# A change to a kernel

A Trainium2 kernel in raw Bass. Each change is traced through the code before it is run; then its result is given, and at the end why.

## The inputs

From the reference program:

~~~python
D_MODEL = 1024
BATCH = 1
SEQ = 256
DEPTH = 1
CHUNK = 64
N_HEADS_A = 4
HEAD_DIM_A = 64
WIDTH_A = N_HEADS_A * 2 * HEAD_DIM_A
Q_BLOCK = 128
N_HEADS_B = 8
HEAD_DIM_B = 64
WIDTH_B = N_HEADS_B * HEAD_DIM_B
N_PREV_CHUNKS = 8
REL_CLIP = 128
IN_COLS = 3 * WIDTH_A + 3 * WIDTH_B + 2 * D_MODEL
N_EXPERTS = 32
TOP_K = 4
D_FF = 1024
SWIGLU_ALPHA = 1.702
SWIGLU_LIMIT = 7.0
EXPERT_BLOCK = 128
DEEPNORM_ALPHA = (2 * DEPTH) ** 0.25
DEEPNORM_BETA = (8 * DEPTH) ** -0.25
LN_EPS = 1e-5
DEPTH_2 = 2
CONV_DIM = D_MODEL // 2
CONV_WIDTH = 3
HG_HEADS = 4
HG_DK = 128
HG_DV = (D_MODEL // 2) // HG_HEADS
HG_FDIM = HG_HEADS * HG_DK
HG_WIDTH = HG_HEADS * HG_DV
SB_HEADS = 16
SB_HEAD_DIM = D_MODEL // SB_HEADS
SB_WIDTH = SB_HEADS * SB_HEAD_DIM
D_FF_2 = 4 * D_MODEL
N_EVEN = (DEPTH_2 + 1) // 2
N_ODD = DEPTH_2 // 2
AB_IN = 3 * CONV_DIM + 2 * HG_FDIM + 2 * HG_WIDTH
AB_MIX = CONV_DIM + HG_WIDTH
EPS = 1e-6
_drawn_inputs = setup_inputs
def setup_inputs(seed=0):
    out = dict(first_inputs(seed))
    for name, value in second_inputs(seed + 1).items():
        if name != "x":
            out[name + "_2"] = value
    return out
def setup_inputs(seed=0):
    import zlib
    import numpy as np
    out = dict(_drawn_inputs(seed))
    spreads = {}
    factors = {'b_gate': 8.0,
     'lambda_q1': 24.707,
     'lambda_k1': 3.845,
     'lambda_q2': 4.682,
     'lambda_k2': 6.963,
     'subln_w': 5.234,
     'rel_bias': 8.0,
     'w_branch_b': 2.9,
     'b_router': 8.0,
     'b_exp_in': 8.0,
     'b_exp_out': 8.0,
     'norm_mix_2': 4.687,
     'norm_mlp_2': 23.16,
     'hg_norm_2': 64.0,
     'lb_logits_2': 7.597,
     'q_norm_2': 200.0,
     'k_norm_2': 200.0,
     'w_qkv_2': 8.0,
     'w_out_c_2': 8.0}
    for name, (base, spread) in spreads.items():
        noise = np.random.default_rng([zlib.crc32(name.encode()), seed]).standard_normal(out[name].shape)
        drawn = base * np.exp(spread * noise) if base else spread * noise
        out[name] = __import__('jax').numpy.asarray(drawn.astype(out[name].dtype))
    for name, factor in factors.items():
        out[name] = (out[name] * factor).astype(out[name].dtype)
    return out
~~~

## The kernel

This version passes the check below. Parts that the changes do not touch are left out, as marked.

~~~python
import math
from contextlib import ExitStack
import concourse.bass as bass
import concourse.mybir as mybir
F32 = mybir.dt.float32
F32R = mybir.dt.float32r
I32 = mybir.dt.int32
ALU = mybir.AluOpType
ACT = mybir.ActivationFunctionType
AX = mybir.AxisListType.X
ds = bass.ds
P = 128
D = 1024
S = 256
TT = S // P
KT = D // P
COLS = 512
CK = 4
RING = 4
# ... lines 20 to 23 left out
EPS_RMS = 1e-6
SCALE = 64 ** -0.5
HA, DA = 4, 64
HB = 8
# ... lines 28 to 32 left out
TOPK = 4
# ... lines 34 to 37 left out
        self.nc, self.ctx, self.dram = nc, ctx, dram
# ... lines 39 to 41 left out
    def sb(self, name, shape, dt=F32, ctx=None):
        return (ctx or self.ctx).enter_context(self.nc.sbuf_tensor(name, shape, dt))
    def sem(self, name):
        return self.ctx.enter_context(self.nc.semaphore(name))
# ... lines 46 to 49 left out
        self.used = c.sem(name + "used")
# ... lines 51 to 82 left out
def make(nc, ctx, dram):
    c = Core(nc, ctx, dram)
    c.ident = c.sb("ident", [P, P])
# ... lines 86 to 93 left out
    c.rv = c.sb("rv", [P, TT])
    c.rs = c.sb("rs", [P, TT])
    c.spill = c.sb("spill", [1, PASSES * E + 1], I32)
    c.psum = ctx.enter_context(nc.psum_tensor("banks", [P, 8, COLS], F32))
    c.bank = [c.psum[:, b, :] for b in range(8)]
# ... lines 99 to 101 left out
    c.used = c.sem("used")
    c.rv_ready = c.sem("rv_ready")
    c.rs_ready = c.sem("rs_ready")
    c.turned = c.sem("turned")
    c.xh_ready = c.sem("xh_ready")
    c.xl_ready = c.sem("xl_ready")
# ... lines 108 to 114 left out
    c.mod_loaded = c.sem("mod_loaded")
# ... lines 116 to 121 left out
def load_chunk(c, sp, n, slot, src, whole=False):
    if not isinstance(n, int) or n >= RING:
        sp.wait_ge(c.used if whole else c.low_ready, n - RING + 1)
    sp.dma_start(c.raw[:, slot], src).then_inc(c.arrived[slot], 16)
def split_high(c, act, n, lap, slot):
    act.wait_ge(c.arrived[slot], lap * 16)
    if not isinstance(n, int) or n >= RING:
        act.wait_ge(c.used, n - RING + 1)
    act.activation(c.wh[:, slot], c.raw[:, slot], ACT.Copy).then_inc(c.high_ready, 1)
# ... lines 131 to 134 left out
def multiply_last(c, pe, n, slot, k0, banks, xh=None, xl=None, long=False):
    xh, xl = xh or c.xth, xl or c.xtl
    pe.wait_ge(c.low_ready, n + 1)
    for m in range(len(banks)):
        toks = slice(m * P, m * P + P)
        for k in range(CK):
            for j, (x, w) in enumerate(((xh, c.wh), (xh, c.wl), (xl, c.wh))):
                mm = pe.matmul(banks[m][:, :], x[:, k0 + k, toks], w[:, slot, k], start=False,
                               stop=k == CK - 1 and j == 2, skip_group_check=long)
# ... lines 144 to 153 stand in the diff
                mm = pe.matmul(banks[m][:, :], x[:, k0 + k, toks], w[:, slot, k],
# ... lines 155 to 164 stand in the diff
            for j, (w, x) in enumerate(((c.wh, xh), (c.wh, xl), (c.wl, xh))):
                mm = pe.matmul(out, w[:, slot, k, cols], x[:, k0 + k, :],
                               start=first and k == 0 and j == 0 and b % 2 == 0,
                               stop=last and k == CK - 1 and j == 2, skip_group_check=True)
    mm.then_inc(c.used, 1)
def linked(c, dve, ins):
    c.chain += 1
    ins.then_inc(c.vec_step, 1)
    dve.wait_ge(c.vec_step, c.chain)
def root_act(c, act, v):
    act.wait_ge(c.rv_ready, v + 1)
    act.activation(c.rs[:, :], c.rv[:, :], ACT.Sqrt).then_inc(c.rs_ready, 1)
def layer_norm_dve(c, dve, v, x, gain, shift):
# ... lines 178 to 185 left out
    dve.reciprocal(c.rv[:, :], c.rv[:, :]).then_inc(c.rv_ready, 1)
    for m in range(TT):
        last = dve.scalar_tensor_tensor(x[:, m], x[:, m], c.mv[:, m, 0:1], gain, ALU.subtract, ALU.mult)
    linked(c, dve, last)
    dve.wait_ge(c.rs_ready, v + 1)
    for m in range(TT):
        last = dve.scalar_tensor_tensor(x[:, m], x[:, m], c.rs[:, m:m + 1], shift, ALU.mult, ALU.add)
    linked(c, dve, last)
def turn_pe(c, pe, v, x, banks, kt=KT):
    for k in range(kt):
# ... lines 196 to 198 left out
        if k % 2:
            t.then_inc(c.turned, 1)
def turn_act(c, act, v, banks, kt=KT, at=0):
    for b in range(kt // 2):
        act.wait_ge(c.turned, v + b + 1)
        act.activation(c.xth[:, at + 2 * b:at + 2 * b + 2, :], banks[b][:, :].rearrange("p (k s) -> p k s", k=2),
                       ACT.Copy).then_inc(c.xh_ready, 1)
def turn_dve(c, dve, v, banks, kt=KT, at=0):
    for b in range(kt // 2):
        dve.wait_ge(c.xh_ready, v + b + 1)
        part = slice(at + 2 * b, at + 2 * b + 2)
# ... lines 210 to 217 left out
        self.layer, self.first, self.count, self.bank = layer, first, count, bank
        self.chunks = PANEL * count
        self.W = c.chunk
        c.parts += 1
        self.stored = 16 * c.parts
# ... lines 223 to 265 left out
def mod_keep_dve(c, dve, part, n):
    dve.wait_ge(c.mod_turned, n + 1)
    blocks = COLS // P
    cols = c.mod_cols[:, part.layer, part.first * blocks:(part.first + part.count) * blocks]
    dve.tensor_copy(cols.rearrange("p (j b) -> p b j", b=blocks),
                    c.bank[part.bank][:, 0:blocks * part.count].rearrange("p (b j) -> p b j", b=blocks)
                    ).then_inc(c.mod_kept, 1)
# ... lines 273 to 281 left out
def phase_in(c):
    nc, d = c.nc, c.dram
    W = c.chunk
    panels = 10
    after = panels * 2
# ... lines 287 to 303 left out
    evacuated = c.sem("in_evacuated")
# ... lines 305 to 307 left out
    with ExitStack() as local, nc.Block() as block:
# ... lines 309 to 316 left out
        def _(sp):
            for m in range(TT):
                sp.dma_start(c.x[:, m], d["x"][0, m * P:m * P + P, :]).then_inc(x_loaded, 16)
            for n in range(LOADED):
                load_chunk(c, sp, W + n, n % RING, rows_cols(w_in, n % 2 * 512, n // 2 * COLS))
            with sp.Fori(0, 3) as i:
                for j in range(4):
                    load_chunk(c, sp, i * 4 + (W + LOADED + j), (LOADED + j) % RING,
                               rows_cols(w_in, j % 2 * 512, i * (2 * COLS) + (3 + j // 2) * COLS))
            for n in range(18, after):
                load_chunk(c, sp, W + n, n % RING, rows_cols(w_in, n % 2 * 512, n // 2 * COLS))
            for n in range(after, after + RING):
                load_chunk(c, sp, W + n, n % RING, ada_source(c, 0, n - after))
# ... lines 330 to 373 left out
        def _(act):
            act.dma_start(gain[:, :], d["ln_in_g"].partition_broadcast(P)).then_inc(norm_loaded, 16)
            act.dma_start(shift[:, :], d["ln_in_b"].partition_broadcast(P)).then_inc(norm_loaded, 16)
            act.dma_start(c.gates[:, TT - 1, :], d["b_gate"][0].partition_broadcast(P)).then_inc(gate_loaded, 16)
            act.dma_start(rel_wide[:, S - 1 - CLIP:S + CLIP], d["rel_bias"][0]).then_inc(bias_loaded, 16)
            for j, name in enumerate(("lambda_q1", "lambda_k1", "lambda_q2", "lambda_k2")):
                act.dma_start(c.lam_in[:, j // 2, j % 2, :], d[name][0].partition_broadcast(P)
                              ).then_inc(c.small_loaded, 16)
            act.dma_start(c.subln[:, :], d["subln_w"][0].partition_broadcast(P)).then_inc(c.small_loaded, 16)
            root_act(c, act, 0)
            for n in range(AHEAD):
                split_high(c, act, W + n, 1, n)
            turn_act(c, act, 0, c.bank)
            for n in range(AHEAD, after):
                split_high(c, act, W + n, (W + n) // RING + 1, n % RING)
        @block.vector
        def _(dve):
# ... lines 391 to 397 left out
            for p in range(panels):
# ... lines 399 to 401 left out
                banks = c.bank[p % 2 * 2:p % 2 * 2 + 2]
# ... lines 403 to 420 left out
        def _(pe):
            pe.wait_ge(ident_step, 2)
            pe.wait_ge(normed, 1)
            turn_pe(c, pe, 0, c.x, c.bank)
            turned_all(c, pe, 0)
            for p in range(panels):
                if p >= 2:
                    pe.wait_ge(evacuated, p - 1)
                for h in range(2):
                    n = 2 * p + h
                    (multiply_cols if kinds[p] == "T" else multiply_rows)(
                        c, pe, W + n, n % RING, h * CK, c.bank[p % 2 * 2:p % 2 * 2 + 2], h == 0, h == 1)
    c.chunk += after
FIRST_MOD = 10
ATTENDED = 2 * HA + HB
def phase_attend(c):
# ... lines 437 to 441 left out
    scored = c.unit_scored = c.sem("scored")
# ... lines 443 to 458 left out
    with ExitStack() as local, nc.Block() as block:
# ... lines 460 to 469 left out
        ss = c.sb("ss", [P, TT, HA], ctx=local)
        cv, sig = c.stats[:, 0].rearrange("p a b -> p (a b)")[:, 0:KT], c.stats[:, 1].rearrange("p a b -> p (a b)")[:, 0:KT]
        part = ModPart(c, 0, 0, FIRST_MOD, 7, at[0:FIRST_MOD, 0, :], a[:, 0].rearrange("p j s -> p (j s)"), "mod0a_")
        W, after = part.W, part.chunks
        EXTRA = after - units
        @block.gpsimd
        def _(pool):
            pool.memset(c.silu[:, :, :], 0.0).then_inc(silu_zero, 1)
        @block.sync
        def _(sp):
            wa, wb = d["w_branch_a"][0], d["w_branch_b"][0]
            for n in range(RING, after):
                load_chunk(c, sp, W + n, n % RING, ada_source(c, 0, n), True)
            for n in range(after, after + 4):
                load_chunk(c, sp, W + n, n % RING, rows_cols((wa, wb)[n % 2], 0, (n - after) // 2 * COLS), True)
            for n in range(after + 4, after + LOADED):
                load_chunk(c, sp, W + n, n % RING, rows_cols(d["w_out"][0], n % 2 * 512, 0))
            sp.wait_ge(c.mod_stored, part.stored)
# ... lines 488 to 542 left out
        def _(act):
# ... lines 544 to 553 left out
            def exps(u):
                act.wait_ge(maxed, u + 1)
                for j in range(2):
                    x = act.activation(e[:, u % 2, j], s[:, u % 2, j], ACT.Exp, bias=nmax[:, u % 2, j:j + 1],
                                       accum_out=total[:, u % 2, j:j + 1])
# ... lines 559 to 666 left out
def phase_merge(c):
    nc, d = c.nc, c.dram
    W = c.chunk
    after = 8
# ... lines 671 to 678 left out
    h_ready = c.sem("h_ready")
# ... lines 680 to 687 left out
    with ExitStack() as local, nc.Block() as block:
# ... lines 689 to 697 left out
        before = c.sb("before", [P, P], ctx=local)
# ... lines 699 to 704 left out
        gate = c.sb("gate", [P, TT, TOPK], ctx=local)
# ... lines 706 to 709 left out
        part = ModPart(c, 0, FIRST_MOD, rest, 3, gb[0:rest, 0, :], gb[:, 1, :], "mod0b_")
# ... lines 711 to 741 left out
        def _(pool):
            pool.memset(ones[:, :], 1.0).then_inc(tri_step, 1)
            pool.wait_ge(tri_step, 1)
            pool.affine_select(out=before[:, :], in_=ones[:, :], compare_op=ALU.is_gt, fill=0.0, base=0,
                               pattern=[[1, P]], channel_multiplier=-1).then_inc(tri_step, 1)
            pool.wait_ge(tri_step, 2)
            pool.iota(number[:, :], pattern=[[1, E]], base=0, channel_multiplier=0,
                      allow_small_or_imprecise_dtypes=True).then_inc(tri_step, 1)
            pool.iota(c.slot_number[:, :], pattern=[[0, 2], [1, CAP]], base=0, channel_multiplier=0,
                      allow_small_or_imprecise_dtypes=True).then_inc(tri_step, 1)
# ... lines 752 to 779 left out
        def _(dve):
            dve.wait_ge(c.gated, 1)
            for p in range(2):
# ... lines 783 to 785 left out
                cols = slice(p * COLS, p * COLS + COLS)
# ... lines 787 to 794 left out
            for p in range(2):
# ... lines 796 to 798 left out
                cols = slice(p * COLS, p * COLS + COLS)
# ... lines 800 to 918 left out
        def sem(signal):
            return c.sem("item_" + signal)
# ... lines 921 to 929 left out
        self.turned = sem("turned")
# ... lines 931 to 953 left out
        bank = c.bank[hid_banks(c, par) + g]
# ... lines 955 to 1036 left out
def swiglu_dve(c, st, dve, it, seq, par, expert, free):
# ... lines 1038 to 1044 left out
    turned = c.psum[:, b0:b0 + 2, :].rearrange("p b (j x) -> p (b j) x", j=CK)
# ... lines 1046 to 1068 left out
def first_chunks():
    turn = [(layer, 2 - layer, which) for layer, which in order_of(True)]
    return ([(1, 0, k) for k in range(FIRST)] + turn)[:EXPERT_SLOTS]
def phase_experts(c):
    nc, d = c.nc, c.dram
    W = c.chunk
# ... lines 1075 to 1091 left out
    def slot(u, j):
# ... lines 1093 to 1104 left out
    with ExitStack() as local, nc.Block() as block:
# ... lines 1106 to 1108 left out
        def _(sp):
            def turn(seq, lap, u, more, later):
# ... lines 1111 to 1127 left out
        def _(act):
# ... lines 1129 to 1135 left out
            def turn(seq, lap, u, more, later):
# ... lines 1137 to 1145 left out
        def _(dve):
# ... lines 1147 to 1149 left out
            def turn(seq, lap, u, more, later):
# ... lines 1151 to 1163 left out
        def _(pe):
# ... lines 1165 to 1183 left out
            def turn(seq, lap, u, more, later):
# ... lines 1185 to 1204 left out
def spill_bodies(c):
# ... lines 1206 to 1255 left out
    def spill_pe(pe):
        pe.sem_inc(st.used, SPILL_SLOTS)
# ... lines 1258 to 1270 left out
D2 = D // 2
CONV = 3
HG = 4
# ... lines 1274 to 1308 stand in the diff
        act.wait_ge(c.turned, v + b + 1)
        for k in (2 * b, 2 * b + 1):
            h = act.activation(c.ht[:, k, :], banks[b][:, k % 2 * S:k % 2 * S + S], ACT.Identity,
                               bias=shift[:, k:k + 1], scale=c.gain_cols[:, k:k + 1])
        h.then_inc(c.xh_ready, 1)
def halve_dve(c, dve, v, parts=range(KT // 2)):
    for b in parts:
        part = slice(2 * b, 2 * b + 2)
        dve.wait_ge(c.xh_ready, v + b + 1)
        linked(c, dve, dve.tensor_copy(c.xth[:, part, :], c.ht[:, part, :]))
        dve.tensor_tensor(c.xtl[:, part, :], c.ht[:, part, :], c.xth[:, part, :].bitcast(F32), ALU.subtract
                          ).then_inc(c.xl_ready, 1)
def turned_half(pe, c, v, h):
    pe.wait_ge(c.xl_ready, v + 2 * h + 2)
FIRST_RMS = 4
def make_second(c):
    c.gate = c.sb("gate_rows", [P, 2, D], ctx=c.two)
    c.diag = c.sb("diag", [P, TT, P], ctx=c.two)
# ... lines 1327 to 1332 stand in the diff
    c.tile_used = c.sem("tile_used")
    c.tiles = 0
def norm_stats_dve(c, dve, v, m, halves):
# ... lines 1336 to 1340 left out
    dve.reciprocal(c.rv[:, m:m + 1], c.rv[:, m:m + 1]).then_inc(c.rv_ready, 1)
def norm_apply_dve(c, dve, v, m, source, gain, shift):
    linked(c, dve, dve.scalar_tensor_tensor(c.x[:, m].rearrange("p (h n) -> p h n", h=2), source, c.mv[:, m, 0:1],
                                            gain.rearrange("p (h n) -> p h n", h=2), ALU.subtract, ALU.mult))
    dve.wait_ge(c.rs_ready, v + 1)
    dve.scalar_tensor_tensor(c.x[:, m], c.x[:, m], c.rs[:, m:m + 1], shift, ALU.mult, ALU.add).then_inc(c.x_ready, 1)
def root_tile_act(c, act, v, m):
    act.wait_ge(c.rv_ready, v + 1)
    act.activation(c.rs[:, m:m + 1], c.rv[:, m:m + 1], ACT.Sqrt).then_inc(c.rs_ready, 1)
def square_tile_act(c, act, m, junk, ready):
    act.wait_ge(c.x_ready, ready)
    act.activation(junk[:, m], c.x[:, m], ACT.Square, accum_out=c.ss[:, m:m + 1]).then_inc(c.squared, 1)
def rms_tile_dve(c, dve, m, squared):
    dve.wait_ge(c.squared, squared)
    linked(c, dve, dve.tensor_scalar(c.ss[:, m:m + 1], c.ss[:, m:m + 1], 1.0 / D, EPS_RMS, ALU.mult, ALU.add))
    dve.reciprocal(c.rv[:, m:m + 1], c.ss[:, m:m + 1]).then_inc(c.rv_ready, 1)
def diag_tile_dve(c, dve, v, m):
    dve.wait_ge(c.rs_ready, v + 1)
    dve.tensor_scalar(c.diag[:, m, :], c.ident[:, :], c.rs[:, m:m + 1], None, ALU.mult).then_inc(c.h_ready, 1)
def scale_turn_tiles_pe(c, pe, ready, banks):
    for m in range(TT):
        pe.wait_ge(c.h_ready, ready + m + 1)
        for k in range(KT):
            t = pe.matmul(banks[k // 2][:, (k % 2) * S + m * P:(k % 2) * S + m * P + P], c.x[:, m, k * P:k * P + P],
                          c.diag[:, m, :], start=True, stop=True)
            if m == TT - 1 and k % 2:
                t.then_inc(c.turned, 1)
# ... lines 1368 to 1402 left out
def low(c, dve, n):
    split_low(c, dve, n, n % RING)
# ... lines 1405 to 1474 left out
def phase_project_ab(c):
    nc, d = c.nc, c.dram
    W = c.chunk
# ... lines 1478 to 1482 left out
    evacuated = c.sem("ab_evacuated")
# ... lines 1484 to 1502 left out
    with nc.Block() as block:
        @block.sync
        def _(sp):
            spill_sp(sp)
            sp.wait_ge(moe_summed, 1)
            for n in range(RING):
                load_chunk(c, sp, n, (W + n) % RING, static_source(c, W + n))
            sp.wait_ge(c.mod_stored, 32)
            gate_load(c, sp, 0)
            load_static(c, sp, RING, 2 * panels + RING)
# ... lines 1513 to 1580 left out
        def _(dve):
# ... lines 1582 to 1597 left out
            for p in range(panels):
# ... lines 1599 to 1619 left out
                for b in range(2):
                    bank = c.bank[p % 2 * 2 + b]
                    wide = bank.rearrange("p (k s) -> p k s", k=2)
                    tiles = slice(2 * b, 2 * b + 2)
# ... lines 1624 to 1633 left out
                last.then_inc(evacuated, 1)
                if p == 2:
                    dve.wait_ge(conv_loaded, 32)
                    dve.wait_ge(evacuated, 3)
# ... lines 1638 to 1648 left out
        def _(pe):
            spill_pe(pe)
            pe.transpose(c.bank[7][:, 0:P], c.ident[:, :], c.ident[:, :]).then_inc(moe_summed, 1)
            scale_turn_tiles_pe(c, pe, 0, c.bank[4:8])
            for p in range(panels):
                if p >= 2:
                    pe.wait_ge(evacuated, p - 1)
                for h in range(2):
                    n = W + 2 * p + h
                    if p == 0:
                        turned_half(pe, c, 16, h)
                    (multiply_cols if kinds[p] == "T" else multiply_rows)(
                        c, pe, n, n % RING, h * CK, c.bank[p % 2 * 2:p % 2 * 2 + 2], h == 0, h == 1)
    c.chunk += 2 * panels
def phase_recur(c):
    nc, d = c.nc, c.dram
    W = c.chunk + PANEL * SCAN_MOD
# ... lines 1666 to 1670 left out
    out_step = c.sem("out_step")
    gated = c.sem("hg_gated")
# ... lines 1673 to 1679 stand in the diff
        mod_rows = c.sb("mod1a_rows", [SCAN_MOD, COLS], ctx=local)
        part = ModPart(c, 1, 0, SCAN_MOD, 7, mod_rows[:, :], kk1[:, 0:2].rearrange("p h s -> p (h s)"), "mod1a_")
# ... lines 1682 to 1684 left out
        def _(sp):
            load_static(c, sp, RING, part.chunks + 4 + LOADED)
            sp.wait_ge(c.mod_stored, part.stored)
        @block.gpsimd
        def _(pool):
            pool.wait_ge(hg_loaded, 16)
            pool.tensor_tensor(c.hg[:, :, :], c.hg[:, :, :], hnorm[:, :].unsqueeze(1).to_broadcast([P, TT, D2]),
                               ALU.mult).then_inc(gated, 1)
        @block.scalar
        def _(act):
# ... lines 1695 to 1703 left out
            act.activation(kk0[:, :, :].rearrange("p h s -> p (h s)").rearrange("p (m n) -> p m n", m=TT),
                           c.psum[:, 4:6, :], ACT.Square).then_inc(out_step, 1)
# ... lines 1706 to 1709 left out
            turn_act(c, act, 20, c.bank[4:6], 4, 4)
# ... lines 1711 to 1716 stand in the diff
                dve.wait_ge(c.paired, l + 1)
# ... lines 1718 to 1722 left out
                m = c.ident[:, :] if l == 0 else c.level_mask[:, l - 1]
# ... lines 1724 to 1746 left out
            dve.tensor_scalar(sq[:, :, :], sq[:, :, :], 1.0 / P, EPS_RMS, ALU.mult, ALU.add).then_inc(out_step, 1)
            dve.wait_ge(out_step, 2)
            dve.reciprocal(sq[:, :, :], sq[:, :, :]).then_inc(out_step, 1)
# ... lines 1750 to 1757 left out
            low(c, dve, W + 2)
            mod_bias_dve(c, dve, part)
            turn_dve(c, dve, 20, c.bank[4:6], 4, 4)
            low(c, dve, W + 3)
# ... lines 1762 to 1771 stand in the diff
                q, k = (c.q, key) if l == 0 else (qq[l % 2], kk[l % 2])
# ... lines 1773 to 1801 left out
            for p in range(2):
                multiply_rows(c, pe, W + p, (W + p) % RING, 0, c.bank[2 - 2 * p:4 - 2 * p], True, False, long=True)
# ... lines 1804 to 1808 left out
            turned_all(c, pe, 20, 4)
# ... lines 1810 to 1826 stand in the diff
    c.relu_ready = c.sem("relu_ready")
    c.act_high = c.sem("act_high")
    c.square_ready = c.sem("square_ready")
    c.act_ready = c.sem("act_ready")
def phase_mlp(c, layer):
    nc, d = c.nc, c.dram
# ... lines 1833 to 1841 stand in the diff
        ah = c.sb(f"act_h{layer}", [P, KT, S], F32R, ctx=local)
        al = c.sb(f"act_l{layer}", [P, KT, S], F32R, ctx=local)
# ... lines 1844 to 1846 left out
        def _(sp):
            def load(i, q, j):
                load_chunk(c, sp, i * QUARTER + (W + q * QUARTER + j), (W + j) % RING,
                           mlp_source(c, layer, i + q, j))
            with sp.Fori(0, QUARTERS - 1) as i:
                for j in range(LOADED, QUARTER):
                    load(i, 0, j)
                for j in range(LOADED):
                    load(i, 1, j)
            for n in range(n_chunks - QUARTER + LOADED, n_chunks + LOADED):
                if not last_phase or n < n_chunks:
# ... lines 1858 to 1864 stand in the diff
                def high_of(j):
# ... lines 1866 to 1868 left out
                for p in range(2):
# ... lines 1870 to 1875 left out
                    act.activation(ah[:, CK * p:CK * p + CK, :], relu[:, p], ACT.Square).then_inc(c.act_high, 1)
                for j in range(6, 10):
                    high_of(j)
# ... lines 1879 to 1887 stand in the diff
                def low_of(j):
                    if j < QUARTER or more:
                        split_low(c, dve, i * QUARTER + (W + j), (W + j) % RING)
                for p in range(2):
# ... lines 1892 to 1898 left out
                    part = slice(CK * p, CK * p + CK)
# ... lines 1900 to 1902 left out
                    low_of(j)
# ... lines 1904 to 1925 stand in the diff
                        j = 4 + 2 * h + p
# ... lines 1927 to 1929 left out
                        else:
                            multiply_rows(c, pe, i * QUARTER + (W + j), (W + j) % RING, h * CK,
                                          (c.bank[p], c.bank[2 + p]), first and h == 0, False, ah, al, True)
# ... lines 1933 to 1936 left out
    c.chunk += n_chunks
SB = 16
SD = D // SB
def phase_qkv(c):
    nc, d = c.nc, c.dram
    W = c.chunk
    panels = 6
    gains_loaded = c.sem("gains_loaded")
    evacuated = c.sem("qkv_evacuated")
    squares = c.sem("head_squares")
    head_rv, head_rs = c.sem("head_rv"), c.sem("head_rs")
    normed = c.sem("head_normed")
    qk_turned = c.sem("qk_turned")
    qk_kept = c.sem("qk_kept")
    masked = c.sem("unseen_step")
    cm = c.sbctx
    c.v16 = c.sb("v16", [P, TT, D], ctx=cm)
    c.qt = c.sb("qt", [P, KT, S], ctx=cm)
# ... lines 1955 to 1961 stand in the diff
        ss = c.sb("head_ss", [P, TT * SB], ctx=local)
        heads = tokens[:, :, :, :].rearrange("p t m (h n) -> p t (m h) n", n=SD)
        squared = c.h[:, :, :].rearrange("p m n -> p (m n)")
        @block.sync
        def _(sp):
# ... lines 1967 to 1972 stand in the diff
            pool.wait_ge(masked, 2)
            pool.affine_select(out=c.unseen[:, :], in_=c.unseen[:, :], compare_op=ALU.is_gt, fill=NEG, base=0,
                               pattern=[[-1, P]], channel_multiplier=1).then_inc(masked, 1)
# ... lines 1976 to 1982 stand in the diff
            for p in range(panels):
                for n in range(2 * p + 2, min(2 * p + 4, 2 * panels)):
                    high(c, act, W + n)
                if p in (1, 3):
                    t = p // 2
                    act.wait_ge(evacuated, p + 1)
# ... lines 1989 to 1991 left out
                    act.activation(ss[:, :], ss[:, :], ACT.Sqrt).then_inc(head_rs, 1)
                if p in (3, 5):
                    t = p // 2 - 1
                    for b in range(4):
                        act.wait_ge(qk_turned, 4 * t + b + 1)
                        act.activation((c.qt, c.kt)[t][:, 2 * b:2 * b + 2, :],
# ... lines 1998 to 2004 stand in the diff
                    dve.wait_ge(gains_loaded, 32)
                    linked(c, dve, dve.tensor_scalar(gain[:, 0], gain[:, 0], SD ** -0.5, None, ALU.mult))
                for n in range(2 * p + 2, min(2 * p + 4, 2 * panels)):
                    low(c, dve, W + n)
                dve.wait_ge(c.used, W + 2 * p + 2)
                cols = slice(p % 2 * COLS, p % 2 * COLS + COLS)
                out = c.v16 if p >= 4 else tokens[:, p // 2]
                dve.tensor_copy(out[:, :, cols], c.psum[:, p % 2 * 2:p % 2 * 2 + 2, :]).then_inc(evacuated, 1)
                if p in (1, 3):
# ... lines 2014 to 2018 left out
                    dve.reciprocal(ss[:, :], ss[:, :]).then_inc(head_rv, 1)
                    dve.wait_ge(evacuated, p + 1)
# ... lines 2021 to 2023 left out
                    dve.tensor_tensor(heads[:, t], heads[:, t], ss[:, :].unsqueeze(2).to_broadcast([P, TT * SB, SD]), ALU.mult
# ... lines 2025 to 2040 stand in the diff
                    for k in range(KT):
                        if t == 1 and k % 2 == 0:
                            pe.wait_ge(qk_kept, k // 2 + 1)
                        for m in range(TT):
                            x = pe.transpose(c.bank[4 + k // 2][:, (k % 2) * S + m * P:(k % 2) * S + m * P + P],
                                             tokens[:, t, m, k * P:k * P + P], c.ident[:, :])
                        if k % 2:
                            x.then_inc(qk_turned, 1)
    c.chunk += 2 * panels
def phase_stick(c):
    nc, d = c.nc, c.dram
    W = c.chunk + PANEL * STICK_MOD
    units = SB
    scored = c.unit_scored
# ... lines 2055 to 2058 left out
    flipped = c.unit_flipped
    keyed = c.unit_keyed
# ... lines 2061 to 2067 stand in the diff
        later = c.sb("later", [P, 2, S + 1], ctx=local)
        at = c.sb("weights_t", [P, 2, 512], ctx=local)
        mod_rows = c.sb("mod1b_rows", [STICK_MOD, COLS], ctx=local)
        part = ModPart(c, 1, SCAN_MOD, STICK_MOD, 7, mod_rows[:, :], rest[:, 0].rearrange("p j s -> p (j s)"), "mod1b_")
# ... lines 2072 to 2074 left out
        def _(sp):
            load_static(c, sp, RING, part.chunks + 4 + LOADED)
# ... lines 2077 to 2082 stand in the diff
            def scores(u):
                if u >= 2:
                    pe.wait_ge(broken, u - 1)
                m, w = u % 2, width(u)
                for j in range(2):
                    half = slice(j * 64, j * 64 + 64)
                    mm = pe.matmul(c.bank[2 * m + j][:, 0:w], c.qt[half, u // 2, m * P:m * P + P],
                                   c.kt[half, u // 2, 0:w], start=True, stop=True)
                mm.then_inc(scored, 1)
            def flip(u):
                pe.wait_ge(weighed, ATTENDED + u + 1)
                if u >= 2:
                    pe.wait_ge(keyed, ATTENDED + u - 1)
# ... lines 2096 to 2100 left out
            def mix(u):
                pe.wait_ge(keyed, ATTENDED + u + 1)
                if u >= 1:
                    pe.wait_ge(kept, ATTENDED + u)
                for j in range(2):
                    for k in range(u % 2 + 1):
                        v0 = (u // 2 * 2 + j) * SD
                        mm = pe.matmul(c.bank[6][:, j * SD:j * SD + SD],
                                       at[:, u % 2, (2 * j + k) * P:(2 * j + k) * P + P], c.v16[:, k, v0:v0 + SD],
                                       start=k == 0, stop=k == u % 2)
                mm.then_inc(mixed, 1)
            scores(0)
            for u in range(units + 2):
                if u + 1 < units:
                    scores(u + 1)
                mod_chunk(c, pe, part, u)
                if 2 <= u < units + 2:
                    mix(u - 2)
                if 1 <= u <= units:
                    flip(u - 1)
            mod_fold_pe(c, pe, part)
            pe.wait_ge(part.done, 1)
            pe.wait_ge(kept, ATTENDED + units)
# ... lines 2124 to 2136 left out
        def _(act):
            mod_bias_load(c, act, part)
            def split(u):
                z = c.psum[:, 2 * (u % 2):2 * (u % 2) + 2, 0:width(u)]
                act.wait_ge(covered, u + 1)
                if u >= 3:
                    act.wait_ge(flipped, ATTENDED + u - 2)
# ... lines 2144 to 2147 left out
            def key(u):
                act.wait_ge(flipped, ATTENDED + u + 1)
                if u >= 2:
                    act.wait_ge(mixed, ATTENDED + u - 1)
# ... lines 2152 to 2164 left out
            mod_store_act(c, act, part)
            act.wait_ge(c.mod_stored, part.stored)
# ... lines 2167 to 2172 stand in the diff
            def cover(u):
                w = width(u)
                dve.wait_ge(scored, ATTENDED + u + 1)
# ... lines 2176 to 2178 left out
            def weigh(u):
                w = width(u)
                dve.wait_ge(broken, u + 1)
                if u >= 1:
                    dve.wait_ge(weighed, ATTENDED + u)
# ... lines 2184 to 2190 left out
            def keep(u):
                dve.wait_ge(mixed, ATTENDED + u + 1)
# ... lines 2193 to 2203 left out
            for n in range(AHEAD):
# ... lines 2205 to 2229 stand in the diff
        with ExitStack() as c.moe:
            make_experts(c)
            with ExitStack() as c.mix:
# ... lines 2233 to 2236 left out
            with ExitStack() as c.exp:
                phase_experts(c)
        with ExitStack() as c.two:
            make_split(c, "2", c.two)
# ... lines 2241 to 2254 stand in the diff
         "norm_mix_2", "norm_mlp_2", "w_in_ab_2", "conv_w_2", "hg_norm_2", "lb_logits_2", "w_out_ab_2",
# ... lines 2256 to 2266 left out
~~~

## The check

Each version is built for the chip and then run in the instruction-level simulator with its race detector on. The run must end, and the outputs must be finite and agree with the reference within bounds. A version can fail by a data race, a semaphore race, a deadlock, NaN or inf, wrong values, a read of memory that it has not written, or a refusal by the build. The simulator fills memory that was never written with NaN and refuses most reads of bytes that still belong to an earlier tile. The race detector takes semaphore waits and drains, with what follows from them, as order. Queue order serves between TensorE's matmuls and transposes, except in the row-tile case below; on another engine it does not order a compute instruction's write after an earlier compute instruction's read, whatever the distance. It also counts as data races, when nothing orders them, two engines on one PSUM bank and 32-partition quadrant, reads included; two matmuls from different row tiles of one tiling mode into one bank and quadrant; and two Pool instructions in which different Q7 cores both read or both write the same 16 partitions, the cores being counted from each operand's start partition. A wait on an engine's compute instruction covers its earlier compute instructions. Most reads of SBUF or PSUM bytes last written under another tensor's name are refused, padding included.

## Change 1, to the kernel above

~~~diff
--- before.py
+++ after.py
@@ -144,10 +144,12 @@
         if m < len(banks) - 1:
             mm.then_inc(c.tile_used, 1)
     mm.then_inc(c.used, 1)
-def multiply_rows(c, pe, n, slot, k0, banks, first, last, xh=None, xl=None, long=False):
+def multiply_rows(c, pe, n, slot, k0, banks, first, last, xh=None, xl=None, long=False, turn=None):
     xh, xl = xh or c.xth, xl or c.xtl
     pe.wait_ge(c.low_ready, n + 1)
     for k in range(CK):
+        if turn is not None and k % 2 == 0:
+            pe.wait_ge(c.xl_ready, turn + (k0 + k) // 2 + 1)
         for m in range(len(banks)):
             toks = slice(m * P, m * P + P)
             for j, (x, w) in enumerate(((xh, c.wh), (xh, c.wl), (xl, c.wh))):
@@ -155,10 +157,12 @@
                                start=first and k == 0 and j == 0, stop=last and k == CK - 1 and j == 2,
                                skip_group_check=long)
     mm.then_inc(c.used, 1)
-def multiply_cols(c, pe, n, slot, k0, banks, first, last, xh=None, xl=None):
+def multiply_cols(c, pe, n, slot, k0, banks, first, last, xh=None, xl=None, turn=None):
     xh, xl = xh or c.xth, xl or c.xtl
     pe.wait_ge(c.low_ready, n + 1)
     for k in range(CK):
+        if turn is not None and k % 2 == 0:
+            pe.wait_ge(c.xl_ready, turn + (k0 + k) // 2 + 1)
         for b in range(COLS // P):
             out = banks[b // 2][:, (b % 2) * S:(b % 2) * S + S]
             cols = slice(b * P, b * P + P)
@@ -1274,35 +1278,13 @@
 CH = S // CHUNK
 def high(c, act, n):
     split_high(c, act, n, n // RING + 1, n % RING)
-def rms_act(c, act, v, junk):
-    act.wait_ge(c.x_ready, v - FIRST_RMS + 1)
-    for m in range(TT):
-        a = act.activation(junk[:, m], c.x[:, m], ACT.Square, accum_out=c.ss[:, m:m + 1])
-    a.then_inc(c.squared, 1)
-    root_act(c, act, v)
 def gain_dve(c, dve, layer, j):
     dve.wait_ge(c.norm_loaded, 64)
     dve.wait_ge(c.mod_kept, layer + 1 if j == 0 else 2 * layer + 1)
     linked(c, dve, dve.scalar_tensor_tensor(c.gain_cols[:, :], mod_cols(c, layer, 3 * j + 1), 1.0,
                                             c.norm_cols[:, layer, j, :], ALU.add, ALU.mult))
-def rms_dve(c, dve, v, layer, j):
-    gain_dve(c, dve, layer, j)
-    dve.wait_ge(c.squared, v - FIRST_RMS + 1)
-    linked(c, dve, dve.tensor_scalar(c.ss[:, :], c.ss[:, :], 1.0 / D, EPS_RMS, ALU.mult, ALU.add))
-    dve.reciprocal(c.rv[:, :], c.ss[:, :]).then_inc(c.rv_ready, 1)
-    dve.wait_ge(c.rs_ready, v + 1)
-    for m in range(TT):
-        last = dve.tensor_scalar(c.diag[:, m, :], c.ident[:, :], c.rs[:, m:m + 1], None, ALU.mult)
-    last.then_inc(c.h_ready, 1)
 def mod_cols(c, layer, vector):
     return c.mod_cols[:, layer, vector * KT:vector * KT + KT]
-def scale_turn_pe(c, pe, banks):
-    for k in range(KT):
-        for m in range(TT):
-            t = pe.matmul(banks[k // 2][:, (k % 2) * S + m * P:(k % 2) * S + m * P + P], c.x[:, m, k * P:k * P + P],
-                          c.diag[:, m, :], start=True, stop=True)
-        if k % 2:
-            t.then_inc(c.turned, 1)
 def modulate_act(c, act, v, banks, layer, j, parts=range(KT // 2)):
     shift = mod_cols(c, layer, 3 * j)
     for b in parts:
@@ -1327,6 +1309,8 @@
     c.ht = c.sb("ht", [P, KT, S], ctx=c.two)
     c.gain_cols = c.sb("gain_cols", [P, KT], ctx=c.two)
     c.ss = c.sb("ss2", [P, TT], ctx=c.two)
+    c.half_ss = c.sb("half_ss", [P, 2, TT], ctx=c.two)
+    c.first_ss = c.sb("first_ss", [P, TT], ctx=c.two)
     c.x_ready = c.sem("x_ready")
     c.squared = c.sem("squared")
     c.h_ready = c.sem("h2_ready")
@@ -1673,7 +1657,8 @@
     yb_ready = c.sem("yb_ready")
     ya_split = c.sem("ya_split")
     added = c.sem("ab_added")
-    with ExitStack() as local, nc.Block() as block:
+    block = c.block
+    with ExitStack() as local:
         qq, kk, key = c.qq, c.kk, c.key
         kk0, kk1 = kk
         sm = [c.h[:, 0, :], c.h[:, 1, :]]
@@ -1711,6 +1696,7 @@
             mod_store_act(c, act, part)
             for n in range(4, 4 + AHEAD):
                 high(c, act, W + n)
+            squares_act(c, act, 0, c.h)
         @block.vector
         def _(dve):
             def mask(l):
@@ -1762,10 +1748,10 @@
             mod_keep_dve(c, dve, part, 1)
             low(c, dve, W + 4)
             dve.wait_ge(c.mod_loaded, 32)
-            add_gated(c, dve, W + 3, c.bank[2:4], 0, c.gate[:, 0])
+            add_first_dve(c, dve, W + 3, c.bank[2:4], c.gate[:, 0])
+            gain_dve(c, dve, 0, 1)
+            add_last_dve(c, dve, 0, W + 4, c.bank[0:2], c.gate[:, 0])
             low(c, dve, W + 5)
-            add_gated(c, dve, W + 4, c.bank[0:2], 1, c.gate[:, 0])
-            dve.sem_inc(c.x_ready, 1)
         @block.tensor
         def _(pe):
             def pairs(l):
@@ -1810,17 +1796,50 @@
             multiply_rows(c, pe, W + 2, (W + 2) % RING, CK, c.bank[2:4], False, True, long=True)
             multiply_last(c, pe, W + 3, (W + 3) % RING, CK, c.bank[0:2], long=True)
     c.chunk = W + 4
-def add_gated(c, dve, used, banks, p, gate):
-    cols = slice(p * COLS, p * COLS + COLS)
+def add_first_dve(c, dve, used, banks, gate):
+    dve.wait_ge(c.used, used)
     for m in range(TT):
-        if p == 1 and m == 0:
-            c.tiles += 1
-            dve.wait_ge(c.tile_used, c.tiles)
-        else:
-            dve.wait_ge(c.used, used)
-        linked(c, dve, dve.tensor_tensor(c.h[:, m, cols], banks[m], gate[:, cols], ALU.mult))
-        last = dve.tensor_tensor(c.x[:, m, cols], c.x[:, m, cols], c.h[:, m, cols], ALU.add)
-    linked(c, dve, last)
+        linked(c, dve, dve.tensor_tensor(c.h[:, m, 0:COLS], banks[m], gate[:, 0:COLS], ALU.mult))
+        last = dve.tensor_tensor(c.x[:, m, 0:COLS], c.x[:, m, 0:COLS], c.h[:, m, 0:COLS], ALU.add)
+    last.then_inc(c.x_ready, 1)
+def gate_tile_dve(c, dve, m, banks, gate):
+    linked(c, dve, dve.tensor_tensor(c.h[:, m, COLS:D], banks[m], gate[:, COLS:D], ALU.mult))
+def add_tile_dve(c, dve, m):
+    dve.tensor_tensor(c.x[:, m, COLS:D], c.x[:, m, COLS:D], c.h[:, m, COLS:D], ALU.add).then_inc(c.x_ready, 1)
+def first_tile_used(c, dve):
+    c.tiles += 1
+    dve.wait_ge(c.tile_used, c.tiles)
+SEEN, SEEN_EACH = 2, 3
+def factor_dve(c, dve, site, m):
+    dve.wait_ge(c.squared, SEEN + SEEN_EACH * site + 2 + m)
+    linked(c, dve, dve.tensor_scalar(c.rv[:, m:m + 1], c.half_ss[:, 1, m:m + 1], 1.0 / D, c.first_ss[:, m:m + 1],
+                                     ALU.mult, ALU.add))
+    dve.reciprocal(c.rv[:, m:m + 1], c.rv[:, m:m + 1]).then_inc(c.rv_ready, 1)
+def add_last_dve(c, dve, site, used, banks, gate):
+    v = FIRST_RMS + TT + TT * site
+    dve.wait_ge(c.squared, SEEN + SEEN_EACH * site + 1)
+    linked(c, dve, dve.tensor_scalar(c.first_ss[:, :], c.half_ss[:, 0], 1.0 / D, EPS_RMS, ALU.mult, ALU.add))
+    first_tile_used(c, dve)
+    gate_tile_dve(c, dve, 0, banks, gate)
+    add_tile_dve(c, dve, 0)
+    factor_dve(c, dve, site, 0)
+    dve.wait_ge(c.used, used)
+    gate_tile_dve(c, dve, 1, banks, gate)
+    diag_tile_dve(c, dve, v, 0)
+    add_tile_dve(c, dve, 1)
+    factor_dve(c, dve, site, 1)
+    diag_tile_dve(c, dve, v + 1, 1)
+def squares_act(c, act, site, junk):
+    v, seen = FIRST_RMS + TT + TT * site, SEEN + SEEN_EACH * site
+    act.wait_ge(c.x_ready, seen + 1)
+    for m in range(TT):
+        a = act.activation(junk[:, m, 0:COLS], c.x[:, m, 0:COLS], ACT.Square, accum_out=c.half_ss[:, 0, m:m + 1])
+    a.then_inc(c.squared, 1)
+    for m in range(TT):
+        act.wait_ge(c.x_ready, seen + 2 + m)
+        act.activation(junk[:, m, COLS:D], c.x[:, m, COLS:D], ACT.Square, accum_out=c.half_ss[:, 1, m:m + 1]
+                       ).then_inc(c.squared, 1)
+        root_tile_act(c, act, v + m, m)
 QUARTERS = 4
 QUARTER = 8
 def make_mlp(c):
@@ -1833,9 +1852,10 @@
     W = c.chunk
     last_phase = layer == 1
     done = layer * 2 * QUARTERS
-    v, turn = FIRST_RMS + 2 + 2 * layer, 22 + 12 * layer
+    turn = 22 + 12 * layer
     n_chunks = QUARTERS * QUARTER
-    with ExitStack() as local, nc.Block() as block:
+    block = c.block
+    with ExitStack() as local:
         c.h = c.sb(f"h_mlp{layer}", [P, TT, D], ctx=local)
         relu = c.sb(f"relu{layer}", [P, 2, CK, S], ctx=local)
         square = c.sb(f"square{layer}", [P, CK, S], ctx=local)
@@ -1858,7 +1878,6 @@
                     load_chunk(c, sp, W + n, (W + n) % RING, static_source(c, W + n))
         @block.scalar
         def _(act):
-            rms_act(c, act, v, c.h)
             modulate_act(c, act, turn, c.bank[4:8], layer, 1)
             act.sem_inc(c.relu_ready, 2) if layer == 0 else None
             def quarter(i, more):
@@ -1879,9 +1898,10 @@
             with act.Fori(0, QUARTERS - 1) as i:
                 quarter(i, True)
             quarter(QUARTERS - 1, not last_phase)
+            if not last_phase:
+                squares_act(c, act, 1, c.h)
         @block.vector
         def _(dve):
-            rms_dve(c, dve, v, layer, 1)
             halve_dve(c, dve, turn)
             dve.sem_inc(c.act_ready, 2) if layer == 0 else None
             def quarter(i, more):
@@ -1904,22 +1924,31 @@
             with dve.Fori(0, QUARTERS - 1) as i:
                 quarter(i, True)
             quarter(QUARTERS - 1, not last_phase)
-            for p in range(2):
-                add_gated(c, dve, W + n_chunks - 1 + p, (c.bank[p], c.bank[2 + p]), p, c.gate[:, 1])
-            dve.sem_inc(c.x_ready, 1)
+            add_first_dve(c, dve, W + n_chunks - 1, (c.bank[0], c.bank[2]), c.gate[:, 1])
+            banks = c.bank[1], c.bank[3]
+            if last_phase:
+                first_tile_used(c, dve)
+                for m in range(TT):
+                    if m:
+                        dve.wait_ge(c.used, W + n_chunks)
+                    gate_tile_dve(c, dve, m, banks, c.gate[:, 1])
+                    add_tile_dve(c, dve, m)
+            else:
+                gain_dve(c, dve, 1, 0)
+                add_last_dve(c, dve, 1, W + n_chunks, banks, c.gate[:, 1])
         @block.tensor
         def _(pe):
-            pe.wait_ge(c.h_ready, 2 * layer + 3)
-            scale_turn_pe(c, pe, c.bank[4:8])
+            scale_turn_tiles_pe(c, pe, TT + 2 * TT * layer, c.bank[4:8])
             def quarter(i, first, last):
                 for p in range(2):
                     pe.wait_ge(c.relu_ready, i * 2 + (done + p + 1))
                     for h in range(2):
                         j = 2 * p + h
-                        if first and p == 0:
-                            turned_half(pe, c, turn, h)
+                        if first and j == 0:
+                            pe.wait_ge(c.xh_ready, turn + 2)
                         multiply_cols(c, pe, i * QUARTER + (W + j), (W + j) % RING, h * CK,
-                                      c.bank[4 + 2 * p:6 + 2 * p], h == 0, h == 1)
+                                      c.bank[4 + 2 * p:6 + 2 * p], h == 0, h == 1,
+                                      turn=turn if first and p == 0 else None)
                 for h in range(2):
                     pe.wait_ge(c.act_ready, i * 2 + (done + h + 3))
                     for p in range(2):
@@ -1955,7 +1984,8 @@
     c.kt = c.sb("kt", [P, KT, S], ctx=cm)
     c.unseen = c.sb("unseen", [P, P], ctx=cm)
     c.ones = c.sb("ones_sb", [P, S], ctx=cm)
-    with ExitStack() as local, nc.Block() as block:
+    block = c.block
+    with ExitStack() as local:
         c.h = c.sb("h_qkv", [P, TT, D], ctx=local)
         tokens = c.sb("qk", [P, 2, TT, D], ctx=local)
         gain = c.sb("qk_gain", [P, 2, SD], ctx=local)
@@ -1967,6 +1997,7 @@
             load_static(c, sp, LOADED, 2 * panels + RING)
         @block.gpsimd
         def _(pool):
+            pool.wait_ge(c.x_ready, SEEN + 2 * SEEN_EACH)
             pool.memset(c.ones[:, :], 1.0).then_inc(masked, 1)
             pool.wait_ge(masked, 1)
             pool.memset(c.unseen[:, :], 0.0).then_inc(masked, 1)
@@ -1976,7 +2007,6 @@
             pool.wait_ge(masked, 3)
         @block.scalar
         def _(act):
-            rms_act(c, act, FIRST_RMS + 3, c.h)
             modulate_act(c, act, 26, c.bank[4:8], 1, 0)
             for j, name in enumerate(("q_norm_2", "k_norm_2")):
                 act.dma_start(gain[:, j, :], d[name][0].partition_broadcast(P)).then_inc(gains_loaded, 16)
@@ -1998,7 +2028,6 @@
                                        c.bank[4 + b].rearrange("p (k s) -> p k s", k=2), ACT.Copy).then_inc(qk_kept, 1)
         @block.vector
         def _(dve):
-            rms_dve(c, dve, FIRST_RMS + 3, 1, 0)
             halve_dve(c, dve, 26)
             for p in range(panels):
                 if p == 1:
@@ -2025,16 +2054,14 @@
                                       ).then_inc(normed, 1)
         @block.tensor
         def _(pe):
-            pe.wait_ge(c.h_ready, 4)
-            scale_turn_pe(c, pe, c.bank[4:8])
+            scale_turn_tiles_pe(c, pe, 2 * TT, c.bank[4:8])
             for p in range(panels):
                 if p >= 2:
                     pe.wait_ge(evacuated, p - 1)
                 for h in range(2):
                     n = W + 2 * p + h
-                    if p == 0:
-                        turned_half(pe, c, 26, h)
-                    multiply_rows(c, pe, n, n % RING, h * CK, c.bank[p % 2 * 2:p % 2 * 2 + 2], h == 0, h == 1)
+                    multiply_rows(c, pe, n, n % RING, h * CK, c.bank[p % 2 * 2:p % 2 * 2 + 2], h == 0, h == 1,
+                                  turn=26 if p == 0 else None)
                 if p in (3, 5):
                     t = p // 2 - 1
                     pe.wait_ge(normed, t + 1)
@@ -2061,7 +2088,8 @@
     mixed = c.unit_mixed
     kept = c.unit_kept
     edge = c.sem("edge")
-    with ExitStack() as local, nc.Block() as block:
+    block = c.block
+    with ExitStack() as local:
         c.h = o = c.sb("o16", [P, TT, D], ctx=local)
         beta = c.sb("beta", [P, 3, 2, S], ctx=local)
         rest = c.sb("one_minus_beta", [P, 2, 2, S], ctx=local)
@@ -2077,6 +2105,7 @@
             sp.wait_ge(c.mod_stored, part.stored)
         @block.gpsimd
         def _(pool):
+            pool.wait_ge(scored, ATTENDED + 1)
             pool.memset(later[:, :, :], 1.0).then_inc(edge, 1)
         @block.tensor
         def _(pe):
@@ -2167,6 +2196,7 @@
             gate_load(c, act, 1)
             for n in range(AHEAD, 4 + AHEAD):
                 high(c, act, W + n)
+            squares_act(c, act, 2, c.h)
         @block.vector
         def _(dve):
             dve.wait_ge(edge, 1)
@@ -2205,25 +2235,28 @@
                 low(c, dve, W + n)
             mod_bias_dve(c, dve, part)
             turn_dve(c, dve, 30, c.bank[4:8])
-            for p in range(2):
-                low(c, dve, W + 2 * p + 2)
-                low(c, dve, W + 2 * p + 3)
-                if p == 0:
-                    dve.wait_ge(c.mod_loaded, 64)
-                else:
-                    mod_keep_dve(c, dve, part, 2)
-                add_gated(c, dve, W + 2 * p + 2, c.bank[2 * p:2 * p + 2], p, c.gate[:, 0])
-            dve.sem_inc(c.x_ready, 1)
+            low(c, dve, W + 2)
+            low(c, dve, W + 3)
+            dve.wait_ge(c.mod_loaded, 64)
+            add_first_dve(c, dve, W + 2, c.bank[0:2], c.gate[:, 0])
+            low(c, dve, W + 4)
+            mod_keep_dve(c, dve, part, 2)
+            gain_dve(c, dve, 1, 1)
+            add_last_dve(c, dve, 2, W + 4, c.bank[2:4], c.gate[:, 0])
+            low(c, dve, W + 5)
     c.chunk = W + 4
 def phase_store(c, out):
     stored = c.sem("stored")
-    with c.nc.Block() as block:
-        @block.sync
-        def _(sp):
-            sp.wait_ge(c.x_ready, TT + 4)
-            for m in range(TT):
-                sp.dma_start(out[0, m * P:m * P + P, :], c.x[:, m]).then_inc(stored, 16)
-            sp.wait_ge(stored, 16 * TT)
+    @c.block.sync
+    def _(sp):
+        seen = SEEN + 3 * SEEN_EACH
+        sp.wait_ge(c.x_ready, seen + 1)
+        for m in range(TT):
+            sp.dma_start(out[0, m * P:m * P + P, 0:COLS], c.x[:, m, 0:COLS]).then_inc(stored, 16)
+        for m in range(TT):
+            sp.wait_ge(c.x_ready, seen + 2 + m)
+            sp.dma_start(out[0, m * P:m * P + P, COLS:D], c.x[:, m, COLS:D]).then_inc(stored, 16)
+        sp.wait_ge(stored, 2 * 16 * TT)
 def program(nc, dram, out):
     with ExitStack() as ctx:
         c = make(nc, ctx, dram)
@@ -2241,14 +2274,16 @@
             make_second(c)
             with ExitStack() as c.hgrn:
                 phase_project_ab(c)
-                phase_recur(c)
-            make_mlp(c)
-            phase_mlp(c, 0)
-            with ExitStack() as c.sbctx:
-                phase_qkv(c)
-                phase_stick(c)
-            phase_mlp(c, 1)
-        phase_store(c, out)
+                with nc.Block() as c.block:
+                    phase_recur(c)
+                    c.hgrn.close()
+                    make_mlp(c)
+                    phase_mlp(c, 0)
+                    with ExitStack() as c.sbctx:
+                        phase_qkv(c)
+                        phase_stick(c)
+                    phase_mlp(c, 1)
+                    phase_store(c, out)
 NAMES = ["x", "ln_in_g", "ln_in_b", "w_in", "b_gate", "lambda_q1", "lambda_k1", "lambda_q2", "lambda_k2",
          "subln_w", "rel_bias", "w_branch_a", "w_branch_b", "w_out", "ln1_g", "ln1_b", "w_router", "b_router",
          "w_exp_in", "b_exp_in", "w_exp_out", "b_exp_out", "ln2_g", "ln2_b", "c_2", "ada_w_2", "ada_b_2",
~~~

### Trace

1. The diff, in order.
- `multiply_rows` and `multiply_cols` gain `turn`, a wait on `c.xl_ready` at every even k.
- `rms_act`, `rms_dve` and `scale_turn_pe` go.
- `make_second` adds `half_ss` [P,2,TT] and `first_ss` [P,TT].
- `phase_recur` drops its own Block for `c.block`; ACT ends with `squares_act(c, act, 0, c.h)`; DVE uses `add_first_dve`, `gain_dve`, `add_last_dve`.
- `add_gated` is split into per-half, per-tile helpers using `x_ready`, `squared`, `rv_ready`, `rs_ready`, `h_ready`, `tile_used`.
- `phase_mlp`: shared block, tile-wise scale and turn into banks 4 to 7, and a new `xh_ready` wait.
- `phase_qkv`: shared block, Pool waits on `x_ready`, PE takes `turn=26`.
- `phase_stick`: shared block, Pool waits on `scored`, site-2 squares.
- `phase_store`: shared block, stores by halves.
- `program`: one Block spans recur through store, with `c.hgrn.close()` inside it.

2. `turn` waits. With k0=0, `turn + (k0 + k) // 2 + 1` gives turn+1 and turn+2; with k0=4 it gives turn+3 and turn+4. `halve_dve` increments `xl_ready` once per pair, so each wait names the pair about to be read. In the MLP, the first output is banks 4:6, which ACT still reads in `modulate_act`. `pe.wait_ge(c.xh_ready, turn + 2)` covers banks 4 and 5. Banks 6:8 come only after turn+4. These close.

3. Counts. `x_ready` and `squared` stand at 2 after the projection. Site 0 raises `x_ready` to 3, 4, 5; site 1 to 6, 7, 8; site 2 to 9, 10, 11; the last MLP to 12, 13, 14. `phase_store` has seen=11 and waits for 12, 13 and 14. `squares_act` waits for seen+1, seen+2 and seen+3, and `factor_dve` for `squared` at seen+2+m. `rv_ready` uses v=6,7, then 8,9, then 10,11. `h_ready` runs 3,4, then 5,6, then 7,8; the PE bases are 2, 4 and 6. All agree.

4. Does the tile handshake hang? DVE adds tile 0 (`x_ready` seen+2), ACT squares it (`squared` seen+2), DVE makes rv, ACT takes the root, and DVE later waits for `rs_ready` v+1. Tile 1 goes the same way. ACT's `high` calls precede `squares_act`: `high(W+5)` needs `used` W+2 and a load gated by `low_ready` W+2, both met before the adds. No cycle is visible.

5. New operands. `first_ss` is linked before `factor_dve` reads it as a [P,1] scalar, which the Trainium skill's VectorE page allows beside an immediate. `half_ss` is written through `accum_out` before each read. The junk halves of `c.h` are written only after the DVE add that read them has raised `x_ready`. `gain_cols` is rewritten only after `halve_dve` has waited for ACT's last modulation. These close.

6. The Pool waits. In qkv, `x_ready` 8 leaves ACT still writing `h_mlp0[:, 1, 512:1024]`. If both scopes start at the same base, that is bytes 6144 to 8191, under `v16`. `unseen` starts at 24576 and `ones` follows, under `act_h0`, whose PE reads ended with `used` W+32. With stacked allocation these do not meet.

7. Recur's DMA store. `sp.wait_ge(c.mod_stored, part.stored)` now binds only SP, and `mod1a_rows` is freed after it. Whether an MLP tensor lands on those bytes before ACT hears from SP depends on left-out sizes. This stays open.

8. The removed block ends leave every value that crosses a phase between engines, and every bank or byte that another engine uses again, to be ordered by waits and drains, with what follows from them. The first crossing is recur to MLP: PE waits for `h_ready` 3 and 4, whose diagonals follow DVE's last reads of banks 0:2. ACT waits for `turned`, which follows that. The MLP to qkv crossing goes the same way through `h_ready` 5 and 6.

9. Crossing from qkv to stick, on PE. The qkv PE loop ends, at p=5, t=1, with eight k of transposes of `tokens[:, 1]` into banks 4 to 7, each pair raising `qk_turned` (5 to 8). ACT then copies banks into `(c.qt, c.kt)[t]`, here `c.kt`, raising `qk_kept` to 5 through 8. What does PE wait for on `qk_kept`? Only `if t == 1 and k % 2 == 0: pe.wait_ge(qk_kept, k // 2 + 1)`, with values 1, 2, 3, 4. Those are the copies into `c.qt`.

10. The next PE code is stick's: definitions of `scores`, `flip` and `mix`, then `scores(0)`. In `scores`, `if u >= 2: pe.wait_ge(broken, u - 1)` is skipped for u=0. With m=0 it issues `pe.matmul(c.bank[2 * m + j][:, 0:w], c.qt[half, u // 2, ...], c.kt[half, u // 2, 0:w], ...)`. It reads `c.kt[:, 0]`, written by ACT's t=1, b=0 copy, whose completion is `qk_kept` 5. No PE wait names 5 or more. The lines of `scores` are all printed and no statement of PE's stands before the call. The old `nc.Block()` end supplied this order; the shared block has none between the phases.

11. Could another wait bring the order along? PE's last waits in qkv are `normed` 2 and `qk_kept` 4. `normed` 2 comes from DVE after panel 3, and `qk_kept` 4 from ACT's t=0 copies. Both precede the `kt` copies; indeed ACT's `kt` copies wait for PE's own `qk_turned` 5. So ACT's write to `c.kt` and PE's read are unordered.

12. PSUM in the same call. `scores(0)` writes banks 0 and 1. Panel 4 of qkv also used banks 0:2, and DVE evacuates it with `dve.tensor_copy(out[:, :, cols], c.psum[:, p % 2 * 2:...])`, `evacuated` 5. PE's greatest wait is `pe.wait_ge(evacuated, p - 1)` at p=5, which is 4. The splits for chunks 10 and 11 are issued in DVE's p=4 trip before that copy, so `low_ready` does not cover it either. That is a PE write against a DVE read of one bank and quadrant with nothing between; the Trainium skill's PSUM page makes it a collision when they overlap.

13. Does timing turn the first fault into an unwritten read? The `kt[:, 0]` copy can start after the first pair of transposes, while PE still has six k of transposes to run, so the bytes probably arrive in time. What remains is the missing order. Stick's Pool wait on `scored` inherits PE's position and repairs neither pair.

14. Ranking. The pairs in steps 10 and 12 are unordered on every schedule: PE against ACT on `c.kt`, and PE against DVE on banks 0 and 1. Step 7 is only possible. The counts and handshakes hold. The forecast is a data race at the start of `phase_stick`, with a read of unwritten `kt` as the less likely first report.

Verdict before the run: it fails with a data race (chance of passing: 5 in 100).

### Result

The version failed with a data race.

~~~text
PsumBankConflict: PSUM bank conflict (core 0): PE WRITE(banks) and the earlier DVE READ(banks) both use PSUM bank 0, partitions 0-31, and nothing orders them: the earlier instruction is DVE instruction #884 and engine PE is only synchronized with DVE instructions through #883.
Prior Instruction I-8833 : DVE TensorCopy wait:S[used]>=120 out=[dt.float32@v16_set:[[2048, 128], [1024, 2], [1, 512]]] in=[dt.float32@banks_set:[[4096, 128], [1, 1024]]]  update:S[qkv_evacuated]++1
Current Instruction I-9255 :  PE Matmult out=[dt.float32@banks_set:[[4096, 128], [1, 128]]] in=[dt.float32@kt_set:[[2048, 64], [1, 128]], dt.float32@qt_set:[[2048, 64], [1, 128]]] start_tensor_calc=True stop_tensor_calc=True tile_size=(64, 128) tile_position=(0, 0) 
~~~

## Trying a fix

Step 12 found this fault: DVE instruction #884, the `v16` copy waiting on `used` 120 and raising `qkv_evacuated`, reads bank 0, which the `scores(0)` matmul I-9255 overwrites. That matmul also reads `kt`, the pair of step 10, so the patch mends both.

~~~diff
--- before.py
+++ after.py
@@ -2074,4 +2074,6 @@
                         if k % 2:
                             x.then_inc(qk_turned, 1)
+            pe.wait_ge(evacuated, panels)
+            pe.wait_ge(qk_kept, KT)
     c.chunk += 2 * panels
 def phase_stick(c):
~~~

`evacuated` reaches 6 after the last copy out of banks 0 to 3, and `qk_kept` reaches 8 after the last `kt` copy, which also frees banks 4 to 7. Neither producer needs a later PE instruction, so no cycle arises. `edge`, behind `scored`, carries this order to Pool and DVE. The main risk is a later crossing the first run never reached: stick into the second MLP, where `h_ready` appears sufficient, or left-out lines of stick. Chance of passing: 82 in 100.

The patched version passed the check.

The run confirms that the two waits clear the check to the end of the kernel; the patched version was not run on a chip, and neither wait was tested alone. The patch cures the fault. It orders a little more than `scores(0)` needs: that call uses banks 0 and 1 and `c.kt[:, 0]`, so `evacuated` 5 and `qk_kept` 5 would do for it, while the patch holds it for 6 and 8. `scores(1)`, the next call on PE, writes banks 2 and 3 with no wait of its own, so it does need `evacuated` 6.

## Why change 1 failed

The rule, two engines on one PSUM bank and quadrant with nothing ordering them, is the check's; the Trainium skill's PSUM page states the hazard too. The block boundary after `phase_qkv` ordered these lines before the change.

The chip has no such order either. An actual overlap there corrupts data; but panel 5's matmuls and the transposes separate the two accesses, so harm on a given run is not settled (not run).

The trace in hindsight. Step 12 names the reported pair exactly. Steps 9 to 11 found a second unordered pair, ACT's `c.kt` copy against PE's read; the message does not report it, and the patched version orders it as well.

Step 6 assumed stacked allocation and a common base, and step 13's timing was a guess. Step 7 rested on left-out sizes; the patched version, which does not touch that wait, settles it for the check only.

To carry over. When separate blocks are merged into one, list the PSUM banks and the SBUF bytes that each engine's instructions of the next phase touch, and check that a wait or an explicit drain before each one, directly or through another engine, follows the last conflicting use of them in the phases before; between TensorE's own matmuls and transposes queue order serves, except in the row-tile case.
